# A change to a kernel

A Trainium2 kernel in raw Bass for eight cores. Each change is traced through the code before it is run; then its result is given, and at the end why.

## The inputs

From the reference program:

~~~python
D_MODEL = 1024
BATCH = 1
SEQ = 512
DEPTH = 2
D_MIX = D_MODEL
GLA_HEADS = 4
GLA_DK = 64
GLA_DV = 128
GLA_WIDTH = GLA_HEADS * GLA_DV
GLA_KEY_WIDTH = GLA_HEADS * GLA_DK
GLA_GATE_RANK = 16
GLA_GATE_TEMP = 16.0
GLA_CHUNK = 64
MLA_HEADS = 4
MLA_NOPE = 128
MLA_ROPE = 64
MLA_QK = MLA_NOPE + MLA_ROPE
MLA_DV = 128
MLA_WIDTH = MLA_HEADS * MLA_DV
MLA_Q_RANK = 256
MLA_KV_RANK = 128
ROPE_THETA = 10000.0
Q_BLOCK = 128
EPS = 1e-6
IN_SPLITS = (GLA_KEY_WIDTH, GLA_KEY_WIDTH, GLA_WIDTH, GLA_GATE_RANK, GLA_WIDTH,
             MLA_Q_RANK, MLA_KV_RANK, MLA_ROPE, MLA_WIDTH)
D_IN = sum(IN_SPLITS)
DEPTH_2 = 1
HEAD_DIM = 64
DIL_GROUPS = ((128, 1), (512, 4), (2048, 16))
N_GROUPS = 3
HEADS_PER_GROUP = 4
N_ATTN_HEADS = N_GROUPS * HEADS_PER_GROUP
ATTN_W = N_ATTN_HEADS * HEAD_DIM
ATTN_OUT_W = HEADS_PER_GROUP * HEAD_DIM
BLK = 128
SGU_CHUNK = 128
SGU_GROUPS = 4
SGU_W = 512
SGU_GROUP_W = SGU_W // SGU_GROUPS
N_BRANCH = 2
MEM_LEN = 256
MEM_HEADS = 4
def setup_inputs(seed=0):
    out = dict(first_inputs(seed))
    for name, value in second_inputs(seed + 1).items():
        if name != "x":
            out[name + "_2"] = value
    return out
def setup_inputs(seed=0):
    import zlib
    import numpy as np
    out = dict(_drawn_inputs(seed))
    spreads = {}
    factors = {'b_gla_gate': 8.0,
     'gla_norm_g': 4.099,
     'mla_q_norm_g': 8.0,
     'mla_kv_norm_g': 8.0,
     'q_head_g': 8.0,
     'k_head_g': 8.0,
     'g_mix_2': 6.139,
     'b_gate_2': 3.853,
     'g_sgu_2': 8.0,
     'g_cross_2': 8.0,
     'g_mem_2': 8.0,
     'g_ffn_2': 11.857}
    for name, (base, spread) in spreads.items():
        noise = np.random.default_rng([zlib.crc32(name.encode()), seed]).standard_normal(out[name].shape)
        drawn = base * np.exp(spread * noise) if base else spread * noise
        out[name] = __import__('jax').numpy.asarray(drawn.astype(out[name].dtype))
    for name, factor in factors.items():
        out[name] = (out[name] * factor).astype(out[name].dtype)
    return out
~~~

## The kernel

This version passes the check below. Parts that the changes do not touch are left out, as marked.

~~~python
from contextlib import ExitStack
import numpy as np
import concourse.bass as bass
from concourse import mybir
ALU = mybir.AluOpType
ACT = mybir.ActivationFunctionType
F32 = mybir.dt.float32
F32R = mybir.dt.float32r
I32 = mybir.dt.int32
U32 = mybir.dt.uint32
AX_X = mybir.AxisListType.X
N_CORES = 8
P = 128
S = 512
D = 1024
T = S // P
DK = D // P
KB = 1024
EPS = 1e-6
NEG = -3.0e38
PAD_SCORE = -1.0e30
DEPTH = 2
GH, GDK, GDV, GCH = 4, 64, 128, 64
NCH = S // GCH
MH, NOPE, ROPE, MDV = 4, 128, 64, 128
QK = NOPE + ROPE
QR_RANK, KV_RANK = 256, 128
COL_QK, COL_V, COL_LR, COL_GG, COL_C, COL_MG = 0, 512, 1024, 1040, 1552, 2000
C_W = QR_RANK + KV_RANK + ROPE
RANK = 16
# ... lines 31 to 33 left out
OWN_ROWS = slice(P - OWN, P)
# ... lines 35 to 46 left out
FFN = FF // FFW
STAGES = 4
HRING = 6
# ... lines 50 to 52 left out
LAST_SLOTS = 8
TEMP_SLOTS = 3
FFN_SLOTS = 4
# ... lines 56 to 59 left out
UNIT = 1024
# ... lines 61 to 64 left out
LOOK_DVE_OWN = 4
# ... lines 66 to 91 left out
    units, blocks = [], {}
    def stream(key, pieces, row0, k_tiles, n, per=2):
        ids = []
        for k0 in range(0, k_tiles, per):
# ... lines 96 to 98 left out
        blocks[key] = ids
# ... lines 100 to 152 left out
        self.known, self.value = known, {}
        self.marks, self.readers, self.bank, self.units = {}, {}, {}, {}
    def add(self, sem, key, by=1):
        self.value[sem] = self.value.get(sem, 0) + by
        self.marks[key] = (sem, self.value[sem])
# ... lines 158 to 160 left out
        self.counts, self.sems, self.engine = counts, sems, engine
        self.seen, self.last = {}, (None, 0)
    def wait_ge(self, sem, value):
        if value > self.seen.get(id(sem), 0):
            self.engine.wait_ge(sem, value)
            self.seen[id(sem)] = value
    def mark(self, sem, *key, frees=None, by=1):
        name, value = self.counts.add(sem, (sem,) + key, by)
        self.last = (self.sems[name], value)
        if frees is not None:
            self.counts.readers.setdefault(frees, []).append(self.counts.marks[(sem,) + key])
        return by
    def raises(self, key, frees=None):
        return self.sems[key[0]], self.mark(*key, frees=frees)
def program(nc, ctx, known, a, out):
    c = Counts(known)
    sems = {name: ctx.enter_context(nc.semaphore(name)) for name in SEMAPHORES}
    def done(*key):
        if known is None:
            return None, 0
        name, value = known.marks[key]
        return sems[name], value
    def at(*key):
        return done(*key)[1]
    def sb(name, shape, dt=F32):
        return ctx.enter_context(nc.sbuf_tensor(name, shape, dt))
    ident = sb("ident", [P, P])
# ... lines 188 to 191 left out
    w_hi = sb("w_hi", [P, HRING, UNIT], F32R)
    w_lo = sb("w_lo", [P, HRING, UNIT], F32R)
# ... lines 194 to 202 left out
    st = sb("st", [P, 640])
# ... lines 204 to 210 left out
    def place(name, shape, at, dt=F32):
# ... lines 212 to 220 left out
    a_hi, a_lo = a_hl[:, 0], a_hl[:, 1]
    xn = place("xn", [P, T, D], 0)
# ... lines 223 to 302 left out
    psum = ctx.enter_context(nc.psum_tensor("psum", [P, 8, 512], F32))
    SS, RS, RV, RT = 0, 32, 64, 128
    DEN, NMX, RD = 160, 200, 240
    MX2, LSE, AL, SUM2, SLOPE, HEAD_SHIFT = 280, 300, 320, 340, 350, 360
    MEM_SS, MEM_RS, SV_SS, SV_RS, OWN_SS, OWN_RS, OWN_REST = 370, 374, 378, 380, 382, 384, 386
    KPS, QS, RQ = 448, 464, 480
    HALF, TRG = 500, 512
    GLA_SS, GLA_RS = 400, 416
    def tile_columns(t):
        half_, odd = divmod(t, 2)
        return slice(half_ * 2 * P + odd, (half_ + 1) * 2 * P, 2)
    def x_tile(ap, t):
# ... lines 315 to 323 stand in the diff
        return ap.rearrange("p (i c) -> p i c", c=8)[:, :, 2:8]
    def by_six(ap):
        return ap[:, 0:KEPT].rearrange("p (i j) -> p i j", j=6)
    def needed_pieces(dst, src):
        to, six = dst.rearrange("p (t i q) -> p t i q", t=T, q=2), by_six(src).rearrange("p i j -> p j i")
        return [(to[:, 2:T, :, 0], six[:, 0:2, :]), (to[:, :, :, 1], six[:, 2:6, :])]
# ... lines 330 to 335 left out
    def unseen(l, i):
        first = mask_at[T] if (l, i) == (1, 1) else mask_at[i]
# ... lines 338 to 340 left out
    units, blocks = weight_units()
# ... lines 342 to 354 left out
    def unit_view(ring, u, kk, n):
        return ring[:, ring_row(u), 0:kk * n].rearrange("p (k n) -> p k n", k=kk)
# ... lines 357 to 367 left out
    IN_FFN = OLD + OLD_SLOTS
    FIRST = IN_FFN + FFN_SLOTS
    EARLY = FIRST + 1
    slot_sem.append(IN_FFN)
# ... lines 372 to 376 left out
    slots += [w_rings[:, s + half_, :] for part_ in (rows[0:HRING - OWN_RING], rows[HRING - OWN_RING:]) for half_ in (0, HRING)
              for s in part_]
    slot_sem += list(range(FIRST, FIRST + RING_SLOTS))
    first_own = blocks[("k2p",)][0][0]
    def last_of(*key):
        return blocks[key][-1][0]
    scored = ("psum_ready", "s", 1, MH - 1, T - 1)
# ... lines 384 to 390 stand in the diff
            (first_own - 4, MORE + 1, ("psum_ready", "go", 1, 1, 1), n_units),
            (first_own + 2, LATE + 1, ("psum_ready", "krT", 1, 1), last_of("v2p")),
            (first_own + 3, TEMP, ("psum_ready", "knT", 1, MH - 1), last_of("u")),
            (first_own + 4, MORE + 3, ("q_roped", 1), n_units),
            (first_own + 6, LATE + 3, scored, last_of("q2", 1)),
            (first_own + 7, LATE + 0, scored, n_units),
            (first_own + 8, MORE + 0, scored, n_units),
            (first_own + 9, LATE + 2, scored, last_of("v2p")),
            (first_own + 10, LATE + 4, scored, last_of("v2p")),
            (first_own + 11, TEMP + 1, scored, last_of("g", 1)),
            (first_own + 12, TEMP + 2, scored, last_of("g", 3)),
# ... lines 402 to 405 left out
    half_ = LAST_SLOTS // 2
# ... lines 407 to 428 left out
    def raw_view(u):
        kk, n, _ = units[u]
        return slots[slot_of[u]][:, 0:kk * n]
    by_vector = {u for l in range(DEPTH) for key in (("mg", l), ("wog", l, 0), ("wog", l, 1))
# ... lines 433 to 439 left out
    for i, (_, name, n) in enumerate(GAINS):
# ... lines 441 to 444 left out
    def gain(name, k):
        return gains[:, row[name] + k:row[name] + k + 1]
    def gains_of(name, n, k=0):
        return gains[:, row[name] + k:row[name] + k + n].unsqueeze(2).to_broadcast([P, n, OWN])
    def own_tiles(ps, n=4):
        return ps[:, 0:n * OWN].rearrange("p (k i) -> p k i", k=n)
    norms = [("norm", 0), ("norm", 1), "mix"]
# ... lines 452 to 456 left out
    def _(engine):
        pe = Engine(c, sems, engine)
        holder, count, done_units, ring = [None] * 8, [0], [0], list(range(8))
        def take(key):
            b = ring[count[0] % len(ring)]
            count[0] += 1
            if holder[b] is not None:
                for reader in (known.readers[holder[b]] if known else []):
                    pe.wait_ge(sems[reader[0]], reader[1])
            holder[b] = key
            c.bank[key] = b
            return psum[:, b, :]
        def skip(n):
            count[0] += n
        def ready(key):
            c.units[key] = done_units[0]
            return pe.mark("psum_ready", *key)
        def transposes(key, pieces, dst_n=P):
# ... lines 475 to 478 left out
            ins.then_inc(sems["psum_ready"], ready(key))
        def product(key, mode, outs, n, hi, lo, x_key=None, sel=token_tile, cols=slice(0, S), k0=0,
                    banks=None, final=True, needed=()):
            first = banks is None
            banks = banks or {}
            total = sum(kk for _, kk in blocks[key])
            k = 0
            for u, kk in blocks[key]:
                pe.wait_ge(*done("w_split", u))
                wh, wl = (unit_view(r, u, kk, n) for r in (w_hi, w_lo))
                for j in range(kk):
                    if x_key is not None:
                        pe.wait_ge(*done(*x_key, k0 + k))
                    for m in outs:
                        if m not in banks:
                            banks[m] = take(key + (m,))
                        if mode == "tok":
                            xh, xl = sel(hi[:, k0 + k, :], m), sel(lo[:, k0 + k, :], m)
                            pairs = [(xh, wh[:, j, :]), (xh, wl[:, j, :]), (xl, wh[:, j, :])]
                            ps = banks[m][:, 0:n]
                        else:
                            f = slice(m * P, min((m + 1) * P, n))
                            if m in needed:
                                xh, xl = needed_columns(hi[:, k0 + k, :]), needed_columns(lo[:, k0 + k, :])
                            else:
                                xh, xl = hi[:, k0 + k, cols], lo[:, k0 + k, cols]
                            pairs = [(wh[:, j, f], xh), (wh[:, j, f], xl), (wl[:, j, f], xh)]
                            ps = banks[m][0:f.stop - f.start, 0:cols.stop - cols.start]
                            if m in needed:
                                ps = by_six(banks[m][0:f.stop - f.start, :])
                        for i, (lhs, rhs) in enumerate(pairs):
                            ins = nc.tensor.matmul(ps, lhs, rhs, start=(first and k == 0 and i == 0),
                                                   stop=(final and k == total - 1 and i == 2))
                        last = k == total - 1
                        if last and m == outs[-1]:
                            done_units[0] += 1
                        if last:
                            ins.then_inc(sems["psum_ready"], ready(key + (m,)))
                    k += 1
                if k < total:
                    done_units[0] += 1
                    ins.then_inc(sems["w_used"], pe.mark("w_used"))
                c.marks[("w_used", u)] = c.marks[("w_used",) if k < total else ("psum_ready",) + key + (outs[-1],)]
            return banks
        def product_by_token(keys, tiles, hi, lo, x_key=None, k0=0):
            for t in tiles:
                for key in keys:
                    ps = take(key + (t,))
                    total = sum(kk for _, kk in blocks[key])
                    k = 0
                    for u, kk in blocks[key]:
                        pe.wait_ge(*done("w_split", u))
                        wh, wl = (unit_view(r, u, kk, 512) for r in (w_hi, w_lo))
                        for j in range(kk):
                            if x_key is not None:
                                pe.wait_ge(*done(*x_key, k0 + k))
                            xh, xl = (x_tile(s_[:, k0 + k, :], t) for s_ in (hi, lo))
                            nc.tensor.matmul(ps, xh, wh[:, j, :], start=(k == 0), stop=False)
                            nc.tensor.matmul(ps, xh, wl[:, j, :], start=False, stop=False)
                            ins = nc.tensor.matmul(ps, xl, wh[:, j, :], start=False, stop=(k == total - 1))
                            k += 1
                        if t == T - 1:
                            done_units[0] += 1
                            if k < total:
                                ins.then_inc(sems["w_used"], pe.mark("w_used"))
                                c.marks[("w_used", u)] = c.marks[("w_used",)]
                    ins.then_inc(sems["psum_ready"], ready(key + (t,)))
                    if t == T - 1:
                        c.marks[("w_used", u)] = c.marks[("psum_ready",) + key + (t,)]
        def norm_transposes(nm, tiles):
# ... lines 549 to 575 stand in the diff
            product(("qk", l), "feat", range(4), 512, a_hi, a_lo, needed=needed[0:2])
            pe.wait_ge(sems["lr_copied"], at("lr_copied", l))
            pe.wait_ge(sems["load_small"], at("load_small"))
            for m in range(2):
                ps = take(("logit", l, m))
                ins = nc.tensor.matmul(ps, gate_up[:, l, m * P:(m + 1) * P], lr_t[:, :], start=True, stop=True)
                ins.then_inc(sems["psum_ready"], ready(("logit", l, m)))
# ... lines 583 to 585 left out
            product(("gg", l), "feat", range(4), 512, a_hi, a_lo, needed=needed)
# ... lines 587 to 591 left out
            def gla_scores(tp):
                both = [take(("gs", l, tp, par)) for par in range(2)]
                for tt in range(2):
                    tok = slice((2 * tp + tt) * P, (2 * tp + tt + 1) * P)
                    for m in range(2):
                        for par in range(2):
# ... lines 598 to 600 left out
                            if (tt, m) == (1, 1):
                                ins.then_inc(sems["psum_ready"], ready(("gs", l, tp, par)))
# ... lines 603 to 615 left out
                    ins.then_inc(sems["psum_ready"], ready(("gu", l, tp, cc)))
# ... lines 617 to 639 left out
                                    ins.then_inc(sems["psum_ready"], ready(("go", l, tp, par)))
# ... lines 641 to 651 left out
            for b in range(2):
                product(("uq", l, b), "tok", range(t0, T), 2 * QK, ct_hi, ct_lo, x_key=("c_split", l),
                        sel=token_tile if l == 0 else query_tile)
# ... lines 655 to 675 left out
            def mla_scores(h):
                pe.wait_ge(sems["qkT"], at("qkT", l, "qr", h // 2))
                r = HALVES[h % 2]
                for tiles in (range(t0, 2), range(2, T)) if h == 0 else (range(t0, T),):
# ... lines 680 to 682 left out
                    for i, ps, n, tok in sums:
                        ins = nc.tensor.matmul(ps[:, 0:n], q_rt[r, h // 2, tok], k_rt[r, h // 2, 0:n],
                                               start=False, stop=True)
                        ins.then_inc(sems["psum_ready"], ready(("s", l, h, i)))
            def mla_turn(h):
                for i in range(t0, T):
                    pe.wait_ge(*done("probs", l, h, i))
# ... lines 690 to 692 left out
            def mla_out(h):
# ... lines 694 to 698 left out
                for j in range(T):
                    pe.wait_ge(*done("probs_t", l, h, j))
                    seen = slice((max(j, t0) - t0) * P, (T - t0) * P)
                    ins = nc.tensor.matmul(ps[:, seen], v_m[:, j, h, :], probs_t[:, j, seen],
                                           start=(j == 0), stop=(j == T - 1))
                ins.then_inc(sems["psum_ready"], ready(("pv", l, h)))
            mla_scores(0)
            for h in range(MH):
                if h + 1 < MH:
# ... lines 708 to 714 stand in the diff
            total = sum(kk for _, kk in blocks[key])
            k = 0
            for u, kk in blocks[key]:
                pe.wait_ge(*done("w_raw", u))
                raw = raw_view(u).rearrange("p (k n) -> p k n", k=kk)
                for j in range(kk):
                    pe.wait_ge(*done(*wait(k)))
                    ins = nc.tensor.matmul(ps[HALVES[j % 2], 0:n], lhs(k), raw[:, j, :], start=(first and k < 2),
                                           stop=(final and k >= total - 2), skip_group_check=True)
                    k += 1
                done_units[0] += 1
                if k < total:
                    ins.then_inc(sems["w_used"], pe.mark("w_used"))
                    c.marks[("w_used", u)] = c.marks[("w_used",)]
            ins.then_inc(sems["psum_ready"], ready(key))
            c.marks[("w_used", u)] = c.marks[("psum_ready",) + key]
        def turn(key, parts, by=fold):
            ps = take(("T",) + key)
            m = 0
            for part_, n in parts:
                pe.wait_ge(*done("staged", *part_))
# ... lines 736 to 739 left out
            ins.then_inc(sems["psum_ready"], ready(("T",) + key))
# ... lines 741 to 747 left out
            ins.then_inc(sems["psum_ready"], ready(("hT", nm, b)))
# ... lines 749 to 768 left out
            ins.then_inc(sems["psum_ready"], ready(("ds", g)))
# ... lines 770 to 775 left out
        ps = take(("wsT",))
        for g in range(4):
            ins = nc.tensor.transpose(ps[:, g * OWN:(g + 1) * OWN], ws[:, g, :], ident[0:OWN, 0:OWN])
        ins.then_inc(sems["psum_ready"], ready(("wsT",)))
# ... lines 780 to 790 left out
                ins.then_inc(sems["psum_ready"], ready(("mix",)))
# ... lines 792 to 801 left out
        ps = take(("dv",))
# ... lines 803 to 817 left out
        ins.then_inc(sems["psum_ready"], ready(("dv",)))
# ... lines 819 to 839 left out
        ps = take(("cs",))
# ... lines 841 to 844 left out
        ins.then_inc(sems["psum_ready"], ready(("cs",)))
# ... lines 846 to 852 left out
        ps = take(("cpv",))
# ... lines 854 to 859 left out
        ins.then_inc(sems["psum_ready"], ready(("cpv",)))
# ... lines 861 to 872 left out
        def ffn_down(i, halves=range(2)):
            for b in halves:
                own_product(("dn", i, b), lambda k: f_prod[:, i % 3, k, :], lambda k: ("f_prod", i), ps=sums[b],
                               first=(i == 0), final=(i == FFN - 1))
# ... lines 877 to 889 left out
    def _(engine):
        act = Engine(c, sems, engine)
        rounded, look_ahead = [0], [LOOK]
        def round_until(n):
            while rounded[0] < min(n, n_units):
                u = rounded[0]
                rounded[0] += 1
                if u in direct:
                    continue
                kk, n_, _ = units[u]
                act.wait_ge(*done("w_raw", u))
                if ring_before(u) is not None:
                    act.wait_ge(*done("w_used", ring_before(u)))
                nc.scalar.activation(w_hi[:, ring_row(u), 0:kk * n_], raw_view(u),
                    ACT.Copy).then_inc(sems["w_hi"], act.mark("w_hi", u))
        def bank_of(*key, look=None):
            if known is not None:
                round_until(known.units[key] + (look or look_ahead[0]))
            act.wait_ge(sems["psum_ready"], at("psum_ready", *key))
# ... lines 909 to 942 stand in the diff
                nc.scalar.activation(a_hi[:, k, 0:n_tok], ps[:, 0:n_tok], ACT.Copy, scale=gain(gname, k)).then_inc(sems["x_hi"],
                    act.mark("x_hi", nm, k))
        for l in range(DEPTH):
# ... lines 946 to 955 stand in the diff
                    act.wait_ge(sems["y_split"], at("y_split", 0, 7))
                nc.scalar.activation(cbuf[:, t, :], ps[:, 0:C_W + RANK], ACT.Copy).then_inc(sems["c_copied"],
                    act.mark("c_copied", l, t, frees=("c", l, t)))
            for t in range(T):
                ps = bank_of("v", l, t)
                nc.scalar.activation(v_g[:, t, :], ps, ACT.Copy).then_inc(sems["v_copied"], act.mark("v_copied", l,
# ... lines 962 to 967 left out
            nc.scalar.activation(lr_t[:, :], ps[0:RANK, :], ACT.Copy).then_inc(sems["lr_copied"],
                act.mark("lr_copied", l, frees=("lrT", l)))
            for m in range(4):
                ps = bank_of("qk", l, m)
                if l == 0 or m >= 2:
                    nc.scalar.activation(whole(qk_t[:, m, :], l), whole(ps, l, True), ACT.Copy).then_inc(sems["qk_copied"],
                        act.mark("qk_copied", l, m, frees=("qk", l, m)))
                else:
                    for dst, src in needed_pieces(qk_t[:, m, :], ps):
                        nc.scalar.activation(dst, src, ACT.Copy).then_inc(sems["qk_copied"], act.mark("qk_copied", l,
# ... lines 978 to 1002 left out
                    act.wait_ge(sems["psum_ready"], at("psum_ready", "s", l - 1, MH - 1, T - 1))
# ... lines 1004 to 1036 left out
            for b in range(2):
                for t in range(t0, T):
                    ps = bank_of("uq", l, b, t)
                    for hh in range(2):
# ... lines 1041 to 1043 left out
                        nc.scalar.activation(sq_act[:, 2 * ((b * (T - t0) + t) % 2) + hh, :], ps[:, hh * QK:(hh + 1) * QK], ACT.Square,
                            accum_out=st[:, col:col + 1]).then_inc(sems["act_sq"], act.mark("act_sq"))
# ... lines 1046 to 1143 left out
        ps = bank_of("T", "q2")
# ... lines 1145 to 1170 left out
        ps = bank_of("sv", 0)
        nc.scalar.activation(sv[:, :], ps, ACT.Gelu_apprx_tanh).then_inc(sems["sv_gelu"],
            act.mark("sv_gelu", frees=("sv", 0)))
        ps = bank_of("T", "u")
        nc.scalar.activation(u_t[:, :, :], own_tiles(ps), ACT.Gelu_apprx_tanh).then_inc(sems["u_gelu"],
            act.mark("u_gelu", frees=("T", "u")))
        ps = bank_of("wsT")
# ... lines 1178 to 1197 left out
        ps = bank_of("dv")
# ... lines 1199 to 1207 left out
        ps = bank_of("T", "qc")
        nc.scalar.activation(qc_t[:, :, :], own_tiles(ps), ACT.Copy).then_inc(sems["qc_copied"],
            act.mark("qc_copied", frees=("T", "qc")))
        ps = bank_of("cs")
# ... lines 1212 to 1221 left out
        ps = bank_of("cpT")
        nc.scalar.activation(pct[:, :, :].rearrange("p m i -> p (m i)"), ps, ACT.Copy).then_inc(sems["pct"],
            act.mark("pct", frees=("cpT",)))
        ps = bank_of("cpv")
# ... lines 1226 to 1230 left out
            act.wait_ge(sems["psum_ready"], at("psum_ready", "T", *before))
# ... lines 1232 to 1235 left out
        for i in range(FFN):
            look = 2 if i >= FFN - 2 else HRING - 1
# ... lines 1238 to 1246 left out
        for b in range(2):
            half_ = slice(b * D // 2, (b + 1) * D // 2)
            act.wait_ge(sems["own_x"], at("own_x", "fin", b))
            nc.scalar.activation(own_sq[OWN_ROWS, half_], x[OWN_ROWS, T - 1, half_], ACT.Square,
                accum_out=st[OWN_ROWS, OWN_SS + b:OWN_SS + b + 1]).then_inc(sems["own_squares"],
                act.mark("own_squares", "fin", b))
        act.wait_ge(sems["own_rs"], at("own_rs", "fin"))
        nc.scalar.activation(xn[OWN_ROWS, T - 1, 0:D // 2], xn[OWN_ROWS, T - 1, 0:D // 2], ACT.Copy,
            scale=st[OWN_ROWS, OWN_RS:OWN_RS + 1]).then_inc(sems["result_act"], act.mark("result_act"))
    @block.vector
    def _(engine):
# ... lines 1258 to 1261 left out
        def split_low(u):
            kk, n_, _ = units[u]
            dve.wait_ge(sems["w_hi"], at("w_hi", u))
# ... lines 1265 to 1274 left out
        def lo_past(key, look=None):
            if known is not None:
                lo_until(known.units[key] + (look or look_ahead[0]))
        def bank_of(*key, look=None):
            lo_past(key, look)
            dve.wait_ge(sems["psum_ready"], at("psum_ready", *key))
            return bank(key)
        def rsqrt(n, scale, sig, first=0, ss=SS, to=RS, rest=-0.5 * EPS, part_=slice(0, P)):
# ... lines 1283 to 1309 left out
        def split_lo(sig, lo, src, hi, frees=None, scalar=None):
            if scalar is None:
                v.tensor_tensor(lo, src, hi.bitcast(F32), ALU.subtract).then_inc(*dve.raises(sig, frees=frees))
            else:
                v.scalar_tensor_tensor(out=lo, in0=src, scalar=scalar, in1=hi.bitcast(F32), op0=ALU.mult,
                    op1=ALU.subtract).then_inc(*dve.raises(sig, frees=frees))
        def norm_tile(nm, t):
            rest = -0.5 * EPS
            if t == T - 1 and nm != norms[0]:
                rest = st[:, HALF + 1:HALF + 2]
                dve.wait_ge(sems["half_squares"], at("half_squares", nm))
                v.tensor_scalar(rest, st[:, HALF:HALF + 1], -0.5 / D, -0.5 * EPS, ALU.mult,
                    ALU.add).then_inc(sems["dve_step"], dve.mark("dve_step"))
            dve.wait_ge(sems["x_squares"], at("x_squares", nm, t))
            rsqrt(1, 1.0 / D, ("x_rs", nm, t), first=t, rest=rest)
            if t == T - 1:
                dve.wait_ge(*dve.last)
                v.tensor_scalar(xn[:, t, 0:D // 2], x[:, t, 0:D // 2], st[:, RS + t:RS + t + 1], None,
# ... lines 1328 to 1340 stand in the diff
        def residual(key, b, tiles):
            for t in tiles:
                ps = bank_of(*key, b, t, look=2)
                v.tensor_tensor(x[:, t, b * 512:(b + 1) * 512], x[:, t, b * 512:(b + 1) * 512], ps,
                    ALU.add).then_inc(sems["dve_step"], dve.mark("dve_step", frees=key + (b, t)))
        def residual_tile(key, halves, nm, t, first=0):
            if t == first:
                dve.wait_ge(*dve.last)
            for b in halves:
                ps = bank_of(*key, b, t, look=2)
                name = ("x", nm, t) if b == 1 else ("x_half", nm) if t == T - 1 else STEP
                v.tensor_tensor(x[:, t, b * 512:(b + 1) * 512], x[:, t, b * 512:(b + 1) * 512], ps,
                    ALU.add).then_inc(*dve.raises(name, frees=key + (b, t)))
# ... lines 1354 to 1426 left out
                    dve.mark("angles"))
        dve.wait_ge(*dve.last)
        v.memset(intra[:, :, :], 0.0).then_inc(sems["dve_step"], dve.mark("dve_step"))
        for l in range(DEPTH):
            nm = ("norm", l)
# ... lines 1432 to 1449 stand in the diff
            else:
                dve.wait_ge(*dve.last)
                v.memset(qk_t[:, 0:2, 0:2 * P:2], 0.0).then_inc(sems["dve_step"], dve.mark("dve_step"))
            for t in range(T):
# ... lines 1454 to 1460 stand in the diff
            dve.wait_ge(*dve.last)
            v.tensor_reduce(st[:, SS:SS + 4], csq[:, :, 0:256], AX_X, ALU.add).then_inc(sems["dve_step"],
                dve.mark("dve_step"))
            dve.wait_ge(*dve.last)
            v.tensor_reduce(st[:, SS + 4:SS + 8], csq[:, :, 256:384], AX_X, ALU.add).then_inc(sems["dve_step"],
                dve.mark("dve_step"))
            dve.wait_ge(*dve.last)
            v.tensor_reduce(st[:, KPS:KPS + 4], csq[:, :, 384:C_W], AX_X, ALU.add).then_inc(sems["dve_step"],
# ... lines 1469 to 1474 left out
            v.tensor_tensor(cbuf[:, :, 0:256], cbuf[:, :, 0:256], st[:,
                RS:RS + 4].unsqueeze(2).to_broadcast([P, T, 256]), ALU.mult).then_inc(sems["dve_step"],
                dve.mark("dve_step"))
            dve.wait_ge(*dve.last)
            v.tensor_tensor(cbuf[:, :, 256:384], cbuf[:, :, 256:384], st[:,
                RS + 4:RS + 8].unsqueeze(2).to_broadcast([P, T, 128]), ALU.mult).then_inc(sems["c_norm"],
# ... lines 1481 to 1556 left out
                        dve.wait_ge(sems["psum_ready"], at("psum_ready", "go", l, tp - 1, par))
# ... lines 1558 to 1731 left out
        def put_on_stage(key, n=512, look=None):
# ... lines 1733 to 1736 left out
                dve.wait_ge(sems["psum_ready"], at("psum_ready", *last_turn))
# ... lines 1738 to 1740 left out
            residual_tile(("wom", DEPTH - 1), (0, 1), "mix", t, first=1)
# ... lines 1742 to 1818 left out
        ps = bank_of("mix")
# ... lines 1820 to 1830 left out
        ps = bank_of("dp", 2)
# ... lines 1832 to 1863 left out
        ps = bank_of("cs")
# ... lines 1865 to 1884 left out
                dve.wait_ge(sems["psum_ready"], at("psum_ready", "dn", i - 3, 1))
# ... lines 1886 to 1890 left out
        for b in range(2):
            own_residual(("dn", FFN - 1), b, "fin")
            half_ = slice(b * D // 2, (b + 1) * D // 2)
# ... lines 1894 to 1903 left out
    def _(engine):
# ... lines 1905 to 1916 left out
        def lo_until(n):
            while split[0] < min(n, n_units):
# ... lines 1919 to 1922 left out
                kk, n_, _ = units[u]
                pool.wait_ge(sems["w_hi"], at("w_hi", u))
# ... lines 1925 to 1927 left out
                    0:kk * n_].bitcast(F32), ALU.subtract).then_inc(sems["w_split"], pool.mark("w_split", u))
# ... lines 1929 to 1954 left out
        for group, cols, first in ((0, slice(0, P), -P), (0, slice(P, 2 * P), -P - 1),
# ... lines 1956 to 1959 left out
            g.iota(part_.bitcast(I32), [[2, cols.stop - cols.start]], base=first, channel_multiplier=-2).then_inc(
# ... lines 1961 to 1968 left out
    def _(engine):
        sp = Engine(c, sems, engine)
        load = nc.sync.dma_start
        def put(sem, dst, src, key=None, **kw):
            load(dst, src, **kw).then_inc(sems[sem], sp.mark(sem, by=16))
            c.marks[key or (sem,)] = c.marks[(sem,)]
        loaded = [0]
        def load_units(n):
            while loaded[0] < min(n, n_units):
                u = loaded[0]
                kk, n_, _ = units[u]
                if freed_by[u] is not None:
                    sp.wait_ge(*done(*freed_by[u]))
                put(slot_semaphore(slot_sem[slot_of[u]]), raw_view(u), a["weights"][u, :, 0:kk * n_], key=("w_raw", u))
                loaded[0] += 1
        def spread(ap, n):
            return ap.partition_broadcast(n)
        xa = a["x"].rearrange("(t p) d -> p t d", p=P)
        for t in range(T):
# ... lines 1988 to 1993 stand in the diff
        put("load_small", gate_up[:, :, :], a["w_gla_gate_up"].rearrange("l r n -> r l n"))
        for l in range(DEPTH):
            put("load_small", headg[:, l, 0, :], spread(a["q_head_g"][l, NOPE:QK], P))
            put("load_small", headg[:, l, 1, :], spread(a["k_head_g"][l, NOPE:QK], P))
        for i in range(T):
# ... lines 1999 to 2001 left out
        load_units(2 * RRING + EARLY_SLOTS)
        sp.wait_ge(*done("w_split", RRING + EARLY_SLOTS - 1))
# ... lines 2004 to 2007 left out
            sp.wait_ge(sems["psum_ready"], at("psum_ready", *key))
# ... lines 2009 to 2014 left out
        for b, ready in enumerate(("result_act", "result")):
            half_ = slice(b * D // 2, (b + 1) * D // 2)
            sp.wait_ge(sems[ready], at(ready))
# ... lines 2018 to 2021 left out
def packed_weights(inputs):
    units, _ = weight_units()
    out = np.zeros((len(units), P, UNIT), np.float32)
    for u, (kk, n, pieces) in enumerate(units):
        at = 0
# ... lines 2027 to 2032 left out
def core_inputs(core, x_all, positions, w_sgu, b_sgu):
    run, odd = divmod(core, 2)
# ... lines 2035 to 2038 left out
    first, second = window[:2 * P], window[2 * P:]
    tiles = np.concatenate([first[0::2], first[1::2], second[0::2], second[1::2]])
# ... lines 2041 to 2052 left out
def kernel(**inputs):
# ... lines 2054 to 2061 left out
    for core in range(N_CORES):
# ... lines 2063 to 2067 left out
    for _ in range(2):
# ... lines 2069 to 2077 left out
    for core in range(N_CORES):
        run, odd = divmod(core, 2)
        result[0, run * P + odd:(run + 1) * P:2] = r.results[core]["out_0"]
    return result
~~~

## The check

Each version is built for the chip and then run in the instruction-level simulator with its race detector on. The run must end, and the outputs must be finite and agree with the reference within bounds. A version can fail by a data race, a semaphore race, a deadlock, NaN or inf, wrong values, a read of memory that it has not written, or a refusal by the build. The simulator fills memory that was never written with NaN and refuses most reads of bytes that still belong to an earlier tile.

## Change 1, to the kernel above

~~~diff
--- before.py
+++ after.py
@@ -315,9 +315,16 @@
         return ap[:, tile_columns(t)]
     def token_tile(ap, t):
         return ap[:, t * P:(t + 1) * P]
-    def mixed_columns(t):
-        first_ = (0, 4, 2, 6)[t]
-        return lambda ap: ap.rearrange("p (i c) -> p c i", c=8)[:, first_:first_ + 2, :]
+    def half_columns(ap, l, half_):
+        if l == 0:
+            return ap[:, half_ * 2 * P:(half_ + 1) * 2 * P]
+        return ap.rearrange("p (g c) -> p g c", c=4)[:, :, 2 * half_:2 * half_ + 2]
+    def half_of_bank(ps, k, l):
+        ps = ps[:, (k % 2) * 2 * P:(k % 2 + 1) * 2 * P]
+        return ps if l == 0 else ps.rearrange("p (g j) -> p g j", j=2)
+    def tile_in_half(ps, t, l):
+        odd = t % 2
+        return ps[:, odd:2 * P:2] if l == 0 else ps.rearrange("p (i a j) -> p a j i", a=2, j=2)[:, odd]
     def mixed_tile(ap, t):
         return ap[:, t:S:T]
     def needed_columns(ap):
@@ -384,7 +391,7 @@
     joins = {0: [(s, None, n_units) for s in range(RRING)]
              + [(EARLY + s, None, RRING + EARLY_SLOTS - 1) for s in range(EARLY_SLOTS)]}
     for u_, *joining in (
-            (first_own - 22, FIRST, ("psum_ready", "hT", ("norm", 1), DK - 1), last_of("wo2", 1)),
+            (first_own - 22, FIRST, ("psum_ready", "hT", ("norm", 1), 1, DK // 2 - 1), last_of("wo2", 1)),
             (first_own - 3, OLD, ("gla_intra", 1, 1, 1), n_units),
             (first_own + 15, IN_FFN + 2, ("psum_ready", "pv", 1, MH - 1), n_units),
             (first_own + 16, OLD + 1, ("exps", 1, MH - 1, T - 1), n_units),
@@ -549,27 +556,68 @@
             banks = []
             for t, cols in tiles:
                 for k in range(DK):
-                    by_vector = nm == norms[0] and t < T - 2
+                    if t == T - 1 and k == 0:
+                        pe.wait_ge(sems["xn"], at("xn", nm, t))
+                    if k == (0 if t < T - 1 else DK // 2):
+                        pe.wait_ge(sems["xn_act"], at("xn_act", nm, t))
+                    if len(banks) < DK:
+                        banks.append(take(("hT", nm, k)))
+                    ins = nc.tensor.transpose(banks[k][:, cols], xn[:, t, k * P:(k + 1) * P], ident[:, :])
+                    if t == T - 1:
+                        ins.then_inc(sems["psum_ready"], ready(("hT", nm, k)))
+        def half_transposes(l, half_):
+            nm, banks = ("norm", l), []
+            for t in (2 * half_, 2 * half_ + 1):
+                for k in range(DK):
+                    by_vector = l == 0 and t < T - 1
                     if (t == T - 1 or by_vector) and k == 0:
                         pe.wait_ge(sems["xn"], at("xn", nm, t))
                     if k == (0 if t < T - 1 else DK // 2) and not by_vector:
                         pe.wait_ge(sems["xn_act"], at("xn_act", nm, t))
-                    if len(banks) < DK:
-                        banks.append(take(("hT", nm, k)))
-                    ins = nc.tensor.transpose(cols(banks[k]) if callable(cols) else banks[k][:, cols], xn[:, t, k * P:(k + 1) * P],
-                                              ident[:, :])
-                    if t == T - 1:
-                        ins.then_inc(sems["psum_ready"], ready(("hT", nm, k)))
+                    if len(banks) <= k // 2:
+                        banks.append(take(("hT", nm, half_, k // 2)))
+                    to = banks[k // 2][:, (k % 2) * 2 * P:(k % 2 + 1) * 2 * P]
+                    ins = nc.tensor.transpose(tile_in_half(to, t, l), xn[:, t, k * P:(k + 1) * P], ident[:, :])
+                    if t % 2 == 1 and k % 2 == 1:
+                        ins.then_inc(sems["psum_ready"], ready(("hT", nm, half_, k // 2)))
+        def product_by_halves(key, l, n, hi, lo, sel, turned_behind):
+            for half_ in range(2):
+                banks, k = {}, 0
+                for i, (u, kk) in enumerate(blocks[key]):
+                    pe.wait_ge(*done("w_split", u))
+                    wh, wl = (unit_view(r, u, kk, n) for r in (w_hi, w_lo))
+                    for j in range(kk):
+                        pe.wait_ge(*done("x_split", ("norm", l), half_, k))
+                        for m in (2 * half_, 2 * half_ + 1):
+                            if k == 0:
+                                banks[m] = take(key + (m,))
+                            ps = banks[m][:, 0:n]
+                            xh, xl = sel(hi[:, k, :], m), sel(lo[:, k, :], m)
+                            nc.tensor.matmul(ps, xh, wh[:, j, :], start=(k == 0), stop=False)
+                            nc.tensor.matmul(ps, xh, wl[:, j, :], start=False, stop=False)
+                            ins = nc.tensor.matmul(ps, xl, wh[:, j, :], start=False, stop=(k == DK - 1))
+                            if k == DK - 1:
+                                if m == T - 1:
+                                    done_units[0] += 1
+                                ins.then_inc(sems["psum_ready"], ready(key + (m,)))
+                        k += 1
+                    if half_ == 1:
+                        if k < DK:
+                            done_units[0] += 1
+                            ins.then_inc(sems["w_used"], pe.mark("w_used"))
+                        c.marks[("w_used", u)] = c.marks[("w_used",) if k < DK else ("psum_ready",) + key + (T - 1,)]
+                    if half_ == 0 and i == turned_behind:
+                        half_transposes(l, 1)
         pe.wait_ge(sems["const"], at("const", "ident"))
         pe.wait_ge(sems["load_gains"], at("load_gains"))
         transposes(("gains",), [(g_rows[0:NROW, :], 0)])
         for l in range(DEPTH):
             nm = ("norm", l)
             t0 = FIRST_TILE[l]
-            norm_transposes(nm, [(t, tile_columns(t) if l == 0 else mixed_columns(t)) for t in range(T)])
+            if l == 0:
+                half_transposes(l, 0)
             sel, needed = (token_tile, ()) if l == 0 else (mixed_tile, range(4))
-            xk = ("x_split", nm)
-            product(("c", l), "tok", range(T), C_W + RANK, a_hi, a_lo, x_key=xk, sel=sel)
+            product_by_halves(("c", l), l, C_W + RANK, a_hi, a_lo, sel, 2 if l == 0 else 1)
             product(("v", l), "tok", range(T), 512, a_hi, a_lo, sel=sel)
             pe.wait_ge(sems["c_copied"], at("c_copied", l, T - 1))
             transposes(("lrT", l), [(cbuf[:, t, C_W:C_W + RANK], t * P) for t in range(T)])
@@ -708,7 +756,12 @@
                     mla_scores(h + 1)
                 mla_turn(h)
                 mla_out(h)
-            product_by_token([("wom", l, 0), ("wom", l, 1)], range(t0, T), a_hi, a_lo, x_key=("y_split", l), k0=GH)
+            out_of = [("wom", l, 0), ("wom", l, 1)]
+            product_by_token(out_of, range(t0, T - 1), a_hi, a_lo, x_key=("y_split", l), k0=GH)
+            product_by_token(out_of[0:1], [T - 1], a_hi, a_lo, k0=GH)
+            if l + 1 < DEPTH:
+                half_transposes(l + 1, 0)
+            product_by_token(out_of[1:2], [T - 1], a_hi, a_lo, k0=GH)
         def own_product(key, lhs, wait, n=512, ps=None, first=True, final=True):
             if ps is None:
                 ps = take(key)
@@ -909,34 +962,37 @@
             return bank(key)
         xn_shared = (("norm", 1), "mix")
         before = {("norm", 1): ("wom", 0, 1, 3), "mix": ("wom", 1, 1, 3)}
-        def norm_squares(nm, tiles=range(T)):
-            if known is not None and nm in before:
+        def scale_tile(nm, t):
+            first = 0 if t < T - 1 else D // 2
+            act.wait_ge(sems["x_rs"], at("x_rs", nm, t))
+            nc.scalar.activation(xn[:, t, first:D], x[:, t, first:D], ACT.Copy,
+                scale=st[:, RS + t:RS + t + 1]).then_inc(sems["xn_act"], act.mark("xn_act", nm, t))
+        def square_half(nm, t):
+            act.wait_ge(*done("x_half", nm))
+            nc.scalar.activation(xn[:, t, 0:D // 2], x[:, t, 0:D // 2], ACT.Square,
+                accum_out=st[:, HALF:HALF + 1]).then_inc(sems["half_squares"], act.mark("half_squares", nm))
+        def square_tile(nm, t, begin=0):
+            act.wait_ge(*done("x", nm, t))
+            nc.scalar.activation(xn[:, t, begin:D], x[:, t, begin:D], ACT.Square,
+                accum_out=st[:, SS + t:SS + t + 1]).then_inc(sems["x_squares"], act.mark("x_squares", nm, t))
+        def norm_squares(nm, tiles):
+            if known is not None:
                 round_until(known.units[before[nm]] + HRING - 4)
-            in_halves = nm != norms[0]
-            def scale(t):
-                first = 0 if t < T - 1 else D // 2
-                act.wait_ge(sems["x_rs"], at("x_rs", nm, t))
-                nc.scalar.activation(xn[:, t, first:D], x[:, t, first:D], ACT.Copy,
-                    scale=st[:, RS + t:RS + t + 1]).then_inc(sems["xn_act"], act.mark("xn_act", nm, t))
             for t in tiles:
-                if t == T - 1 and in_halves:
-                    act.wait_ge(*done("x_half", nm))
-                    nc.scalar.activation(xn[:, t, 0:D // 2], x[:, t, 0:D // 2], ACT.Square,
-                        accum_out=st[:, HALF:HALF + 1]).then_inc(sems["half_squares"], act.mark("half_squares", nm))
-                act.wait_ge(*done("x", nm, t))
-                if t == tiles[0] and nm in xn_shared:
+                if t == T - 1:
+                    square_half(nm, t)
+                if t == tiles[0]:
                     act.wait_ge(*done("xn_free", nm))
-                begin = 0
-                if t == T - 1 and in_halves:
-                    begin = D // 2
-                nc.scalar.activation(xn[:, t, begin:D], x[:, t, begin:D], ACT.Square,
-                    accum_out=st[:, SS + t:SS + t + 1]).then_inc(sems["x_squares"], act.mark("x_squares", nm, t))
-                if in_halves:
-                    scale(t)
-            if nm == norms[0]:
-                scale(T - 2)
-                scale(T - 1)
-                round_until(1)
+                square_tile(nm, t, D // 2 if t == T - 1 else 0)
+                scale_tile(nm, t)
+        def round_half(l, half_, ks, look=0):
+            nm = ("norm", l)
+            for k in ks:
+                ps = bank_of("hT", nm, half_, k // 2, look=look)
+                if l > 0 and half_ == 0 and k >= GH:
+                    act.wait_ge(sems["psum_ready"], at("psum_ready", "wom", l - 1, 1, T - 1))
+                nc.scalar.activation(half_columns(a_hi[:, k, :], l, half_), half_of_bank(ps, k, l), ACT.Copy,
+                    scale=gain(nm, k)).then_inc(sems["x_hi"], act.mark("x_hi", nm, half_, k))
         def norm_round(nm, gname, n_tok=S):
             for k in range(DK):
                 ps = bank_of("hT", nm, k, look=HRING - 4 + (k >= 4) + (k >= 6))
@@ -946,10 +1002,30 @@
             nm = ("norm", l)
             t0 = FIRST_TILE[l]
             n_q = (T - t0) * P
-            norm_squares(nm)
+            first_units = [u for u, _ in blocks[("c", l)]]
             if l == 0:
+                square_tile(nm, 0)
+                square_tile(nm, 1)
+                round_until(first_units[0] + 1)
+                square_tile(nm, 2)
+                round_until(first_units[1] + 1)
                 act.wait_ge(sems["gains"], at("gains"))
-            norm_round(nm, nm)
+                round_half(l, 0, range(5))
+                round_until(first_units[2] + 1)
+                round_half(l, 0, range(5, DK))
+                square_tile(nm, 3)
+                round_until(first_units[3] + 1)
+                scale_tile(nm, T - 1)
+            else:
+                norm_squares(nm, range(T - 1))
+                round_half(l, 0, range(GH))
+                square_half(nm, T - 1)
+                square_tile(nm, T - 1, D // 2)
+                round_until(first_units[2] + 1)
+                round_half(l, 0, range(GH, DK))
+                scale_tile(nm, T - 1)
+                round_until(first_units[3] + 1)
+            round_half(l, 1, range(DK))
             for t in range(T):
                 ps = bank_of("c", l, t)
                 if t == 0 and l > 0:
@@ -1328,13 +1404,21 @@
                     ALU.mult).then_inc(sems["xn"], dve.mark("xn", nm, t))
         def first_tile(nm, t):
             norm_tile(nm, t)
-            if t < T - 2:
+            if t < T - 1:
                 dve.wait_ge(*dve.last)
                 v.tensor_scalar(xn[:, t, :], x[:, t, :], st[:, RS + t:RS + t + 1], None,
                     ALU.mult).then_inc(sems["xn"], dve.mark("xn", nm, t))
+        def split_half(l, half_, ks, look=None):
+            nm = ("norm", l)
+            for k in ks:
+                ps = bank_of("hT", nm, half_, k // 2, look=0)
+                dve.wait_ge(sems["x_hi"], at("x_hi", nm, half_, k))
+                split_lo(("x_split", nm, half_, k), half_columns(a_lo[:, k, :], l, half_), half_of_bank(ps, k, l),
+                         half_columns(a_hi[:, k, :], l, half_), frees=("hT", nm, half_, k // 2) if k % 2 == 1 else None,
+                         scalar=gain(nm, k))
         def norm_split(nm, gname, n_tok=S):
             for k in range(DK):
-                ps = bank_of("hT", nm, k, look=(1 if nm == norms[0] else 2) + k // 2)
+                ps = bank_of("hT", nm, k, look=2 + k // 2)
                 dve.wait_ge(sems["x_hi"], at("x_hi", nm, k))
                 split_lo(("x_split", nm, k), a_lo[:, k, 0:n_tok], ps[:, 0:n_tok], a_hi[:, k, 0:n_tok],
                          frees=("hT", nm, k), scalar=gain(gname, k))
@@ -1432,18 +1516,26 @@
             t0 = FIRST_TILE[l]
             n_q = (T - t0) * P
             if l == 0:
-                for t in range(T):
+                for t in range(2):
                     first_tile(nm, t)
                     if t == 0:
                         ps = bank_of("gains", look=-1)
                         dve.wait_ge(*dve.last)
                         v.tensor_copy(gains[:, :], ps[:, 0:NROW]).then_inc(sems["gains"],
                             dve.mark("gains", frees=("gains",)))
+                split_half(l, 0, range(DK))
+                for t in range(2, T):
+                    first_tile(nm, t)
             else:
-                for t in range(T):
+                for t in range(T - 1):
                     residual_tile(("wom", l - 1), (0, 1), nm, t)
                     norm_tile(nm, t)
-            norm_split(nm, nm)
+                residual_tile(("wom", l - 1), (0,), nm, T - 1)
+                split_half(l, 0, range(GH))
+                residual_tile(("wom", l - 1), (1,), nm, T - 1)
+                norm_tile(nm, T - 1)
+                split_half(l, 0, range(GH, DK))
+            split_half(l, 1, range(DK))
             if l == 0:
                 lo_until(6)
                 angles()
@@ -1454,7 +1546,7 @@
                 lo_past(("c", l, t))
                 dve.wait_ge(sems["c_copied"], at("c_copied", l, t))
             csq = xn[:, 0:2, :].rearrange("p a b -> p (a b)")[:, 0:T * C_W].rearrange("p (t w) -> p t w", t=T)
-            dve.wait_ge(sems["psum_ready"], at("psum_ready", "hT", nm, DK - 1))
+            dve.wait_ge(sems["psum_ready"], at("psum_ready", "hT", nm, 1, DK // 2 - 1))
             dve.wait_ge(*dve.last)
             v.tensor_tensor(csq, cbuf[:, :, 0:C_W], cbuf[:, :, 0:C_W], ALU.mult).then_inc(sems["dve_step"],
                 dve.mark("dve_step"))
@@ -1988,6 +2080,8 @@
             put(f"load_x{t}", x[:, t, :], xa[:, t, :], key=("x", norms[0], t))
             if t == 0:
                 put("load_gains", g_rows[0:NROW, :], a["gains"])
+            else:
+                load_units(t)
         load_units(RRING + 1)
         put("load_place_sg_b", st[:, TRG + AT:TRG + 2 * AT].bitcast(I32), a["positions"], key=("place_read",))
         load_units(RRING + EARLY_SLOTS)
~~~

### Trace

1. The hunks, in order.
- Column helpers: `half_columns`, `half_of_bank` and `tile_in_half` replace `mixed_columns`.
- `joins`: the FIRST slot now waits for `hT`, norm 1, half 1, bank 3.
- PE: `half_transposes` packs two k tiles into one PSUM bank. `product_by_halves` replaces the c product. `v` loses `x_key`. The last wom tile is split around `half_transposes(l + 1, 0)`.
- ACT: `scale_tile`, `square_half`, `square_tile` and `round_half`, with a new order for both layers.
- DVE: `first_tile` now scales t=2, `split_half` is new, the order changes, and the csq wait has a new key.
- SP: `load_units(t)` follows x tiles 1 to 3.

2. Do the columns agree? At layer 0, tile t goes to `odd:2*P:2` inside half t//2, giving column half*256 + 2i + odd, which equals `tile_columns`. At layer 1, bank index 4i + 2a + j is g = 2i+a with j. `half_columns` puts it at 4g + 2*half + j = 8i + 4a + 2*half + j. The old first columns were 0, 4, 2, 6 for t = 0..3, and the new ones are 2*half + 4*odd: 0, 4, 2, 6. Token order is (j, i), as with the old (c, i). `mixed_tile` m=0,1 reads columns 0,1 mod 4, all of half 0; m=2,3 read half 1. The layouts agree.

3. Is any PSUM data lost by packing? Bank k//2 gets 256 columns for k even and 256 for k odd. The transposes do not accumulate. A later one may clear bits, but the Trainium skill's PSUM page says bits, not data, are cleared. The `ready` comes at t odd, k odd, which is the last write of the bank. No data is lost.

4. Bank recycling at layer 0: gains takes b0, half 0 takes b1..b4, c0 b5, c1 b6, half 1 takes b7, b0, b1, b2. b1 and b2 wait for `split_half` k=1 and k=3, registered by `frees` at k odd. DVE waited for x_hi of that k, so ACT has also read. Then c2 takes b3 and c3 takes b4, released by k=5 and k=7. The total is 8 hT takes as before, so later bank positions keep their parity.

5. Bank recycling at layer 1, relative positions: wom tiles take 0..6, half 0 takes 7, 0, 1, 2, the last wom takes 3, c0 and c1 take 4 and 5, half 1 takes 6, 7, 0, 1. Position 1 waits for DVE split k=5. DVE reaches it after `norm_tile(T-1)`, which needs ACT `square_half` and `square_tile`. Both come before ACT's round of k 4..7, and nothing there needs half 1. No cycle.

6. Does PE order deadlock? Layer 1: PE runs wom 0 for t=3, half 0 transposes (xn_act 0 and 1), wom 1 for t=3, then c units 0 and 1 (k 0..3), then half 1. DVE runs residual b=0 of t=3, splits k 0..3, residual b=1, norm tile, splits k 4..7. ACT scales tile 3 after rounding k 4..7, which needs only half 0 and wom 1. The chain goes forward. Layer 0: half 1 waits for xn 2 and 3 after k 0..5; DVE finishes all eight splits first, and ACT squares tile 3 after rounding half 0. Forward as well.

7. `look=0` is passed, but `look or look_ahead[0]` turns it into the engine's default. With a default up to HRING=6, layer 0 rounds units 0..5, whose ring rows are fresh. At layer 1, half 0 has D0 done units: unit D0+5 needs unit D0-1, finished. Half 1 starts from D0+2: unit D0+7 needs D0+1, released by wom 1 before it. The value of `LOOK` is in left-out lines; nothing printed makes it larger.

8. Does the loader block? Unit `first_own - 22` now waits for a transpose that needs c units 0 and 1, and ACT also needs c unit 2. Where that unit lies relative to c of layer 1 is in left-out lines. The printed sizes suggest it lies past the four c units, but this cannot be closed in full.

9. Who protects a_hi and a_lo? wom reads k 4..7 (`k0=GH`). ACT writes k<4 first, and for k>=GH waits for `wom, l-1, 1, T-1`. DVE writes a_lo k>=4 after the residual that waited for the same mark. Half 1 writes meet PE reads of half 0 in the same row, but the columns are disjoint, so the bytes are too.

10. Dropped waits: `v` has no `x_key`, but PE has waited for all of both halves in c. The wom tail has none, but the earlier tiles waited for y_split of k 4..7. Gains: DVE reads `gain` after x_hi, which ACT raises after waiting for `gains`. xn: csq waits for the last bank of half 1, and ACT squares tile 3 of layer 1 after `xn_free` was met at tile 0.

11. Counts: `w_used` is raised for units 0..2 in half 1 only, the last use, and the last unit maps to psum_ready of c tile 3. done_units rises four times, once per unit. `xn_act` marks follow ACT's order, and PE only waits for tiles that ACT scales.

12. Do ACT and DVE meet in one bank? After x_hi k=0, DVE reads columns 0..255 of the bank while ACT may read columns 256..511 of it for k=1. No wait separates them. The Trainium skill's PSUM page lists a ScalarE read with a VectorE read of one bank and quadrant as a collision on silicon. Both are reads of disjoint bytes, so as a data race there is no conflict; whether the simulator counts two reads as a bank conflict is not shown in the printed lines.

13. Operands: `scalar_tensor_tensor` has one PSUM input and F32 views of [P,128,2] shapes that match. The early SP loads go to free slots.

14. Forecast: layout, waits and banks close. The riskiest new access is the shared bank of step 12, with the loader position of step 8 second. The early overwrite of a_hi is closed by `act.wait_ge(sems["psum_ready"], at("psum_ready", "wom", l - 1, 1, T - 1))`. A pass is the likelier result, with a bank conflict as the main alternative.

Verdict before the run: it passes the check (chance of passing: 64 in 100).

### Result

The version failed with a data race.

~~~text
PsumBankConflict: PSUM bank conflict (core 0): DVE READ(psum) and the earlier Activation READ(psum) both use PSUM bank 1, partitions 0-31, and nothing orders them: the earlier instruction is Activation instruction #9 and engine DVE is only synchronized with Activation instructions through #8.
Prior Instruction I-3621 : ACT Activation out=[dt.float32r@a_hl_set+512:[[8192, 128], [1, 256]]] in=[dt.float32@psum_set+768:[[4096, 128], [1, 256]], 0, dt.float32@gains_set+5:[[84, 128], [1, 1]], 0] func=ActivationFunctionType.Copy  update:S[x_hi]++1
Current Instruction I-4704 : DVE TensorScalarPtr wait:S[x_hi]>=1 out=[dt.float32r@a_hl_set+4096:[[8192, 128], [1, 256]]] in=[dt.float32@psum_set+512:[[4096, 128], [1, 256]], dt.float32@gains_set+4:[[84, 128], [1, 1]], dt.float32@a_hl_set:[[8192, 128], [1, 256]]] op0=AluOpType.mult reverse0=False op1=AluOpType.subtract reverse1=False apply_transpose=False is_tensor_scalar_addr=False is_scalar_tensor_tensor=True is_tensor_tensor_scan=False negate_second_output=False  update:S[x_split]++1
~~~

## Trying a fix

Step 12 found it. The message's Activation #9, which reads `psum_set+768`, is `round_half` for k=1; DVE reads `psum_set+512` for k=0 after `x_hi>=1`. Both are in bank 1. `split_half` has to wait for the odd k of each pair.

~~~diff
--- before.py
+++ after.py
@@ -1413,5 +1413,5 @@
             for k in ks:
                 ps = bank_of("hT", nm, half_, k // 2, look=0)
-                dve.wait_ge(sems["x_hi"], at("x_hi", nm, half_, k))
+                dve.wait_ge(sems["x_hi"], at("x_hi", nm, half_, k | 1))
                 split_lo(("x_split", nm, half_, k), half_columns(a_lo[:, k, :], l, half_), half_of_bank(ps, k, l),
                          half_columns(a_hi[:, k, :], l, half_), frees=("hT", nm, half_, k // 2) if k % 2 == 1 else None,
~~~

ACT reads each packed bank twice, and the wait now counts both reads, in both layers and halves. Every range given to `split_half` holds whole pairs. At layer 0, k=4 now waits for k=5, past `round_until(first_units[2] + 1)`, which needs no split from DVE, so no cycle appears. No semaphore total changes. The remaining risk is a fault hidden behind this early one, such as the loader position of step 8. Chance of passing: 80 in 100.

The patched version passed the check.

The passing run confirms the added wait and shows no second fault in the check; the patched version was not run on a chip. The patch cures the fault at both layers and both halves. It gives up the overlap of DVE's split of an even k with ACT's rounding of the odd k in the same bank, and keeps the packing and the halves.

## Why change 1 failed

The deciding rule is stated by the Trainium skill's PSUM page and applied by the check: two engines must not access one bank × quadrant together, reads against reads and disjoint columns included. Before the change each k had its own bank, so ACT had left the bank once `x_hi` of that k arrived. A chip can be harmed too: the page measured `PSUM_COLLISION` and wrong read data. This kernel's overlap on a chip was not run.

The trace in hindsight. Step 12 found the pair and then let it go: "Both are reads of disjoint bytes, so as a data race there is no conflict". It assumed that bytes decide. It cited the skill page's rule, yet left open whether the simulator applies it, although the check reports a bank conflict as a data race. Step 14's "layout, waits and banks close" is false for the waits and the banks, and contradicts step 12.

Step 4 is right that ACT is done when DVE splits an odd k, but it checked only when the bank is released and never tested the even k. The loader doubt of step 8 is no second fault: the patched version keeps those lines and its run ended. The order of the units and the value of `LOOK` stand in left-out lines, so for steps 7 and 8 this rests on the passing run and not on the printed code.

Step 1's "`v` loses `x_key`" is false, and so step 10 is wrong to list `v` among the dropped waits: the line of the `v` product is unchanged in the diff and had no `x_key` before. This has no effect on the result, since PE waits for both halves in the c product. Step 13's "[P,128,2] shapes" hold for layer 1 only: at layer 0 the message prints 256 plain columns, and its output is `float32r`. This too has no effect on the result.

To carry over. When a change packs two tiles into one PSUM bank, check that the accesses of any two different engines to the same bank × quadrant are ordered by a wait. Disjoint columns and read-only access do not help.
